# A change to a kernel

A Trainium2 kernel in Tile for eight cores. Each change is traced through the code before it is run; then its result is given, and at the end why.

## The inputs

From the reference program:

~~~python
D_MODEL = 1024
BATCH = 1
SEQ = 256
DEPTH = 2
HEAD_DIM = 64
ATT_WIDTH = D_MODEL // 2
ATT_HEADS = ATT_WIDTH // HEAD_DIM
SG_WIDTH = D_MODEL // 4
SG_GROUPS = 4
SG_GROUP_DIM = SG_WIDTH // SG_GROUPS
CONV_WIDTH = D_MODEL // 4
MIX_WIDTH = ATT_WIDTH + SG_WIDTH + CONV_WIDTH
Q_OFF = 0
K_OFF = Q_OFF + ATT_WIDTH
V_OFF = K_OFF + ATT_WIDTH
SGU_OFF = V_OFF + ATT_WIDTH
SGV_OFF = SGU_OFF + SG_WIDTH
CA_OFF = SGV_OFF + SG_WIDTH
CG_OFF = CA_OFF + CONV_WIDTH
IN_COLS = CG_OFF + CONV_WIDTH
MOBA_BLOCK = 256
MOBA_TOPK = 3
Q_CHUNK = 128
SG_CHUNK = 128
CONV_TAPS = 31
ROPE_THETA = 10000.0
N_EXPERTS = 16
N_EXPERT_GROUPS = 4
EXPERTS_PER_GROUP = N_EXPERTS // N_EXPERT_GROUPS
TOP_K = 2
D_EXPERT = D_MODEL // 2
LN_EPS = 1e-5
NEG = -1e30
DEEPNORM_ALPHA = (2.0 * DEPTH) ** 0.25
DEEPNORM_BETA = (8.0 * DEPTH) ** -0.25
kernel_name = "hymba_moba_gmlp_conformer_grouped_moe"
_drawn_inputs = setup_float32
def setup_float32(seed: int = 0) -> dict:
    key = jax.random.key(0)
    ks = jax.random.split(key, 24)
    f32 = jnp.float32
    nrm = lambda k, shape, sc: jax.random.normal(k, shape, f32) * sc
    gain = lambda k, shape: 1.0 + 0.02 * jax.random.normal(k, shape, f32)
    return {
        "x": jax.random.normal(ks[0], (BATCH, SEQ, D_MODEL), f32),
        "ln_in_g": gain(ks[1], (D_MODEL,)),
        "ln_in_b": nrm(ks[2], (D_MODEL,), 0.02),
        "w_in": nrm(ks[3], (DEPTH, D_MODEL, IN_COLS), D_MODEL ** -0.5),
        "w_out": nrm(ks[4], (DEPTH, MIX_WIDTH, D_MODEL), MIX_WIDTH ** -0.5 * DEEPNORM_BETA),
        "sg_ln_g": gain(ks[5], (DEPTH, SG_WIDTH)),
        "sg_ln_b": nrm(ks[6], (DEPTH, SG_WIDTH), 0.02),
        "sg_w": nrm(ks[7], (DEPTH, SG_GROUPS, SG_CHUNK, SG_CHUNK), SG_CHUNK ** -0.5),
        "sg_b": gain(ks[8], (DEPTH, SG_GROUPS, SG_CHUNK)),
        "conv_w": nrm(ks[9], (DEPTH, CONV_TAPS, CONV_WIDTH), CONV_TAPS ** -0.5),
        "conv_b": nrm(ks[10], (DEPTH, CONV_WIDTH), 0.02),
        "conv_ln_g": gain(ks[11], (DEPTH, CONV_WIDTH)),
        "conv_ln_b": nrm(ks[12], (DEPTH, CONV_WIDTH), 0.02),
        "ln_mix_g": gain(ks[13], (DEPTH, D_MODEL)),
        "ln_mix_b": nrm(ks[14], (DEPTH, D_MODEL), 0.02),
        "w_router": nrm(ks[15], (D_MODEL, N_EXPERTS), D_MODEL ** -0.5),
        "router_bias": nrm(ks[16], (N_EXPERTS,), 0.01),
        "w_gate": nrm(ks[17], (DEPTH, N_EXPERTS, D_MODEL, D_EXPERT), D_MODEL ** -0.5),
        "w_up": nrm(ks[18], (DEPTH, N_EXPERTS, D_MODEL, D_EXPERT), D_MODEL ** -0.5),
        "w_down": nrm(ks[19], (DEPTH, N_EXPERTS, D_EXPERT, D_MODEL), D_EXPERT ** -0.5 * DEEPNORM_BETA),
        "ln_ffn_g": gain(ks[20], (DEPTH, D_MODEL)),
        "ln_ffn_b": nrm(ks[21], (DEPTH, D_MODEL), 0.02),
    }
def setup_float32(seed=0):
    import zlib
    import numpy as np
    out = dict(_drawn_inputs(seed))
    spreads = {}
    factors = {'sg_ln_g': 14.596,
     'sg_ln_b': 17.202,
     'sg_b': 4.627,
     'conv_b': 3.012,
     'conv_ln_g': 4.413,
     'conv_ln_b': 8.0}
    for name, (base, spread) in spreads.items():
        noise = np.random.default_rng([zlib.crc32(name.encode()), seed]).standard_normal(out[name].shape)
        drawn = base * np.exp(spread * noise) if base else spread * noise
        out[name] = __import__('jax').numpy.asarray(drawn.astype(out[name].dtype))
    for name, factor in factors.items():
        out[name] = (out[name] * factor).astype(out[name].dtype)
    return out
def setup_inputs():
    return {k: jnp.asarray(v).astype(jnp.bfloat16) for k, v in setup_float32(0).items()}
~~~

## The kernel

This version passes the check below. Parts that the changes do not touch are left out, as marked.

~~~python
import numpy as np
import ml_dtypes
from concourse import mybir
import concourse.bass as bass
BF = mybir.dt.bfloat16
F32 = mybir.dt.float32
I32 = mybir.dt.int32
ALU = mybir.AluOpType
ACTF = mybir.ActivationFunctionType
AX = mybir.AxisListType
GROUPS = [list(range(8))]
ALL = ("core_a", "core_b", "hbm")
ALPHA = float((2.0 * 2) ** 0.25)
EPS = 1e-5
C_GELU = 0.7978845608028654
def input_shard_spec():
    return {
        "x": (None, ALL, None),
        "sg_w": (None, None, ("core_b", "hbm"), None),
        "sg_b": (None, None, ("core_b", "hbm")),
        "w_gate": (None, ALL, None, None),
        "w_up": (None, ALL, None, None),
        "w_down": (None, ALL, None, None),
    }
def _consts():
# ... lines 26 to 29 left out
    iota = np.tile(np.arange(1, 129, dtype=np.float32)[None, :], (128, 1))
    cmask = np.where(q[None, :] <= q[:, None], 0.0, -1e30).astype(np.float32)
    cb = np.concatenate([cmask, tri, iota], axis=1).astype(bf)
    inv = 10000.0 ** (-np.arange(32, dtype=np.float32) / 32)
    ang = np.arange(256, dtype=np.float32)[:, None] * inv[None, :]
# ... lines 35 to 37 left out
    s64 = np.concatenate([-sin, sin], 0)
    rope = np.concatenate(
        [np.concatenate([c64 * 0.125, c64], 0), np.concatenate([s64 * 0.125, s64], 0)], axis=1
    ).astype(np.float32)
    pid, t, hf, c, r, p = np.ogrid[:8, :32, :2, :2, :4, :16]
    m = (c == pid // 4) & (32 * r + 16 * hf + p <= 32 * (pid % 4) + t)
    return ident.astype(bf), cb, rope, m.reshape(256, 256).astype(np.float32).astype(bf)
def kernel(tc, ins, outs):
    nc = tc.nc
    id_np, cb_np, rope_np, tril_np = _consts()
    id_d = nc.inline_tensor(id_np, name="k_id")
    cb_d = nc.inline_tensor(cb_np, name="k_cb")
    rope_d = nc.inline_tensor(rope_np, name="k_rope")
    tril_d = nc.inline_tensor(tril_np, name="k_tril")
    pid = nc.partition_id()
# ... lines 53 to 59 left out
    ):
        V, S, G, T = nc.vector, nc.scalar, nc.gpsimd, nc.tensor
        def ps(shape, dt=F32):
            return pp.tile(shape, dt, name="ps", tag="ps")
        DEP = mybir.DependencyInfo(mybir.DependencyClass.Sync, mybir.DependencyReason.DATA)
        def load(out, in_, after=None):
            d = nc.sync.dma_start(out=out, in_=in_)
            if after is not None:
                tc.add_manual_dep(d.ins, after.ins.name, DEP, reason="load behind send")
            return d
        x_sb = ap.tile([32, 1024], BF, name="x_sb", tag="htm")
        load(x_sb[:], ins["x"][0])
        ident_ = cp.tile([128, 128], BF, name="ident")
        ident = ident_[:]
        load(ident, id_d[:, :])
        fill = cp.tile([128, 512], BF, name="fill")
        o1024, o256, ones = (fill[:, i * 128 : (i + 1) * 128] for i in range(3))
# ... lines 77 to 79 left out
        cb = cp.tile([128, 384], BF, name="cb")
        cmask, tri, iota = (cb[:, i * 128 : (i + 1) * 128] for i in range(3))
        pa0 = cp.tile([16, 128], BF, name="pa0")
        pb = cp.tile([124, 128], BF, name="pb")
        locs = {}
        def load_loc(l, parts, after=None):
            if l not in locs:
                locs[l] = wp.tile([128, 8, 1024], BF, name=f"loc{l}", tag="loc")
            w = ins["w_in"][l].rearrange("(k p) c -> p k c", p=128)
            for i in parts:
                load(locs[l][:, :, i * 256 : (i + 1) * 256], w[:, :, 1536 + i * 256 : 1792 + i * 256], after)
        qkvs = {}
        def load_qkv(l, parts, after=None):
            if l not in qkvs:
                qkvs[l] = tuple(wp.tile([128, 8, 2, 64], BF, name=f"{n}{l}", tag=n) for n in ("qk", "qs", "wv"))
            qk, qs, v = qkvs[l]
            w = ins["w_in"][l].rearrange("(k p) c -> p k c", p=128)
            for i in parts:
                load((qk[:, :, 0, :], qk[:, :, 1, :], v[:, :, 0, :])[i], w[:, :, bass.ds(pid * 64 + i * 512, 64)], after)
        def arrange_qkv(qkv, copy):
            qk, qs, v = qkv
            copy(qs[:, :, :, 0:32], qk[:, :, :, 32:64])
            copy(qs[:, :, :, 32:64], qk[:, :, :, 0:32])
            copy(v[:, :, 1, :], v[:, :, 0, :])
        wos = {}
        def load_out(l, parts, after=None):
            if l not in wos:
                wos[l] = wp.tile([128, 8, 1024], BF, name=f"wo{l}", tag="wo")
            w = ins["w_out"][l].rearrange("(k p) c -> p k c", p=128)
            for k, n in parts:
                load(wos[l][:, k : k + n, :], w[:, k : k + n, :], after)
        moe = {}
        def load_exp(l, nm, e, after=None, parts=((0, 4), (4, 4))):
            key = {"g": "w_gate", "u": "w_up", "d": "w_down"}[nm]
            shp = [128, 4, 1024] if nm == "d" else [128, 8, 512]
            if (l, nm, e) not in moe:
                moe[(l, nm, e)] = wp.tile(shp, BF, name=f"w{nm}{l}{e}", tag=f"wd{e}" if nm == "d" else f"w{nm}{l}{e}")
            w = moe[(l, nm, e)]
            src = ins[key][l, e].rearrange("(k p) f -> p k f", p=128)
            for b, n in parts:
                if nm == "d":
                    load(w[:, :, b * 128 : (b + n) * 128], src[:, :, b * 128 : (b + n) * 128], after)
                else:
                    load(w[:, b : b + n, :], src[:, b : b + n, :], after)
        load_loc(0, (2,))
        load(pa0[0:8, :], ins["ln_in_g"][:].rearrange("(r c) -> r c", c=128))
        load(pa0[8:16, :], ins["ln_in_b"][:].rearrange("(r c) -> r c", c=128))
        load(pb[:], ins["conv_w"][:, :, :].flatten().rearrange("(r c) -> r c", c=128))
        load_loc(0, (3,))
        paA = cp.tile([20, 128], BF, name="paA")
        paC = cp.tile([64, 128], BF, name="paC")
        rw = cp.tile([1, 272], BF, name="rw")
        wr_b = cp.tile([128, 8, 16], BF, name="wr_b")
        sgw = ap.tile([32, 2, 4, 128], BF, name="sgw", tag="fr1")
        tril = cp.tile([32, 256], BF, name="tril")
        rope = cp.tile([128, 2, 256], F32, name="rope")
        off = {}
        r = 0
        for n in ("sg_ln_g", "sg_ln_b", "conv_ln_g", "conv_ln_b", "conv_b", "ln_mix_g", "ln_mix_b", "ln_ffn_g", "ln_ffn_b"):
            off[n] = r
            r += 16 if n.startswith("ln") else 4
        nrow = r
        def load_rows(names, tr):
            for n in names:
                m = 16 if n.startswith("ln") else 4
                o = off[n]
                t_, o = (paA, o) if o < 20 else (paC, o - 20)
                dst = t_[o : o + m, :]
                load(dst, ins[n][:, :].flatten().rearrange("(r c) -> r c", c=128), tr)
        load_rows(("sg_ln_g", "sg_ln_b", "conv_ln_g", "conv_ln_b", "conv_b"), None)
        load(tril[:], tril_d[bass.ds(pid * 32, 32), :])
        epst = cp.tile([128, 2], F32, name="epst")
        G.memset(epst[:, 0:1], EPS)
        G.memset(epst[:, 1:2], 4 * EPS)
        S.preload_act_table_set("natural_log_exp_and_others")
        def bcast(apx, n):
            return apx.unsqueeze(1).to_broadcast([128, n, apx.shape[-1]])
        class Norm:
            def __init__(self, z, n, ones_ap, gb, nm, eps=0):
                self.z, self.n, self.o, self.nm, self.eps = z, n, ones_ap, nm, eps
                self.g, self.b = (a.unsqueeze(2).to_broadcast([128, n, 32]) for a in gb)
            def squares(self, a=slice(None)):
                if a.start in (None, 0):
                    self.zz = tp.tile([128, self.n, 2, 32], BF, name=f"zz{self.nm}")
                V.tensor_copy(self.zz[:, a, 0, :], self.z[:, a])
                if self.eps:
                    V.tensor_tensor(self.zz[:, a, 1, :], self.z[:, a], self.z[:, a], op=ALU.mult)
                else:
                    S.activation(self.zz[:, a, 1, :], self.z[:, a], ACTF.Square)
            def sums(self):
                self.st = ps([128, 64])
                for k in range(self.n):
                    T.matmul(self.st[:], self.o, self.zz[:, k].rearrange("p a t -> p (a t)"), start=(k == 0), stop=(k == self.n - 1))
            def var_sq(self):
                self.var = tp.tile([128, 32], F32, name=f"var{self.nm}")
                S.activation(self.var[:], self.st[:, 0:32], ACTF.Square)
            def var_sub(self):
                V.tensor_tensor(self.var[:], self.st[:, 32:64], self.var[:], op=ALU.subtract)
            def var_pow(self):
                S.activation(self.var[:], self.var[:], ACTF.Ln, bias=epst[:, self.eps : self.eps + 1])
                S.activation(self.var[:], self.var[:], ACTF.Exp, scale=-0.5)
            def rstd(self):
                self.var_sq()
                self.var_sub()
                self.var_pow()
            def center(self):
                self.d = tp.tile([128, self.n, 32], F32, name=f"d{self.nm}")
                V.tensor_tensor(self.d[:], self.z, bcast(self.st[:, 0:32], self.n), op=ALU.subtract)
                V.tensor_tensor(self.d[:], self.d[:], self.g, op=ALU.mult)
            def scale(self):
                return V.tensor_tensor(self.d[:], self.d[:], bcast(self.var[:], self.n), op=ALU.mult)
            def shift(self, out, eng=None):
                return (eng or V).tensor_tensor(out, self.d[:], self.b, op=ALU.add)
        def open_coll(stream, *dsts):
            ctx = tc.collective(replica_groups=GROUPS, shared_outs=[d[:] for d in dsts], sems=len(dsts), stream=stream)
            return ctx, ctx.__enter__(), dsts
        def send(opened, *pairs, **kw):
            ctx, cc, dsts = opened
            incs = [cc.remote_dma_broadcast_einops(d, s_, remote_sem=sem, **kw) for sem, (d, s_) in zip(cc.sems, pairs)]
            for sem, inc, dst in zip(cc.sems, incs, dsts):
                cc.wait_inc(sem, inc, acquire=[dst[:]])
            last = cc.last_trigger
            ctx.__exit__(None, None, None)
            return last
        def warm(n):
            w = ps([128, 512])
            for _ in range(n):
                T.matmul(w[:], ident, fill[:], start=True, stop=True)
        def split(dst_hi, dst_lo, src):
            V.tensor_copy(dst_hi, src)
            return V.tensor_tensor(dst_lo, src, dst_hi, op=ALU.subtract)
        cwT = cp.tile([128, 124], F32, name="cwT")
        def taps(l, h):
            return cwT[:, l * 62 : (l + 1) * 62].rearrange("p (j h) -> p h j", h=2)[:, h]
        def diag_pool(dg, l, h, begin, end):
            for j in range(begin, end, 4):
                m = min(4, end - j)
                G.tensor_tensor(
                    dg[:, h, j : j + m, :],
                    ident.unsqueeze(1).to_broadcast([128, m, 128]),
                    taps(l, h)[:, j : j + m].unsqueeze(2).to_broadcast([128, m, 128]),
                    op=ALU.mult,
                )
        def diag_dve(dg, l, h, begin):
            for j in range(begin, 31):
                V.tensor_scalar(dg[:, h, j, :], ident, taps(l, h)[:, j : j + 1], None, op0=ALU.mult)
        diag = wp.tile([128, 2, 31, 128], BF, name="dg0", tag="dg")
        Hp = cp.tile([128, 8, 8, 32], BF, name="Hp")
        opened = open_coll("Hp", Hp)
        pidw = cp.tile([1, 1], BF, name="pidw")
        V.tensor_copy(pidw[:], ident_[0:1, bass.ds(pid, 1)])
        pT0 = cp.tile([128, 16], F32, name="pT0")
# ... lines 232 to 234 left out
        h_own = ap.tile([128, 8, 32], F32, name="h_own0", tag="h_own")
        hb = ap.tile([128, 8, 32], BF, name="hb0", tag="hb")
        xz = ap.tile([128, 8, 32], F32, name="xz", tag="z")
        V.tensor_copy(xz[:], tx[:])
        ln = Norm(xz[:], 8, o1024, (pT0[:, 0:8], pT0[:, 8:16]), "8")
        ln.squares()
        ln.sums()
        ln.rstd()
        t = ps([128, 16], BF)
        T.transpose(t[:], pa0[:], ident[0:16, 0:16])
        V.tensor_copy(pT0[:], t[:])
        ln.center()
        t = ps([128, 124], BF)
        T.transpose(t[:], pb[:], ident[0:124, 0:124])
        V.tensor_scalar(cwT[:], t[:], 0.5, None, op0=ALU.mult)
        diag_pool(diag, 0, 0, 0, 8)
        warm(4)
        ln.scale()
        gate = ln.shift(hb[:])
        ln.shift(h_own[:])
        S.preload_act_table_set("exp_and_others")
        pT = cp.tile([128, 84], F32, name="pT")
        wrg = cp.tile([128, 2, 8, 16], F32, name="wrg")
        gwb = cp.tile([32, 2, 2, 16], F32, name="gwb")
        rbias = cp.tile([32, 16], F32, name="rbias")
        wsT = cp.tile([128, 2, 4, 2, 32], BF, name="wsT")
        nident = cp.tile([32, 32], F32, name="nident")
        def prm(name, l, n=8):
            return pT[:, off[name] + n * l : off[name] + n * l + n]
        def prepare_rows(pa, o, n):
            t = ps([128, 64], BF)
            T.transpose(t[:, 0:n], pa[:], ident[0:n, 0:n])
            V.tensor_copy(pT[:, o : o + n], t[:, 0:n])
        sgm = [ap.tile([32, 4, 256], BF, name=f"sgm{l}", tag=f"fs{l}") for l in range(2)]
        def prepare_mixer():
            sgv = sgw[:].rearrange("t l g (r h p) -> t (l g) h r p", h=2, p=16)
            for l in range(2):
                for h in range(2):
                    for c in range(2):
                        o = h * 128 + c * 64
                        G.tensor_tensor(
                            sgm[l][:, :, o : o + 64].rearrange("t a (r p) -> t a r p", p=16),
                            sgv[:, 4 * l : 4 * l + 4, h],
                            tril[:, o : o + 64].rearrange("t (r p) -> t r p", p=16).unsqueeze(1).to_broadcast([32, 4, 4, 16]),
                            op=ALU.mult,
                        )
        def mixer_rows(l):
            t = ps([128, 8, 32], BF)
            for a in range(4):
                for h in range(2):
                    T.transpose(t[:, a * 2 + h, :], sgm[l][:, a, h * 128 : (h + 1) * 128], ident[0:32, 0:32])
            S.activation(wsT[:, l], t[:].rearrange("p (g h) t -> p g h t", g=4), ACTF.Copy)
        onef = cp.tile([128, 32], F32, name="onef")
        wrx = cp.tile([128, 2, 8, 16], F32, name="wrx")
        def prepare_router(l):
            for w, nm in ((wrg, "ln_mix_g"), (wrx, "ln_mix_b")):
                G.tensor_tensor(w[:, l], wr_b[:], prm(nm, l).unsqueeze(2).to_broadcast([128, 8, 16]), op=ALU.mult)
        def router_rows(l):
            t = ps([32, 2, 8, 16])
            for i, w in enumerate((wrg, wrx)):
                T.matmul(t[:, i].rearrange("t k e -> t (k e)"), onef[:], w[:, l].rearrange("p k e -> p (k e)"), start=True, stop=True)
            if l == 0:
                t2 = ps([32, 16])
                T.matmul(t2[:], ones[0:1, 0:32], rw[:, 0:16], start=True, stop=True)
            def finish():
                V.tensor_reduce(gwb[:, l], t[:].rearrange("t a k e -> t a e k"), axis=AX.X, op=ALU.add)
                if l == 0:
                    V.tensor_copy(rbias[:], t2[:])
            return finish
        gr = cp.tile([128, 9, 2, 2, 32], BF, name="gr")
        def gather_h(opened, hb):
            return send(opened, (Hp[:].rearrange("p r k t -> p r (k t)"), hb[:].rearrange("p k t -> p (k t)")), repeat="R p f -> S p R f")
        for l in range(2):
            gather_h(opened, hb)
            if l == 0:
                load_qkv(0, (0, 1), gate)
                load_loc(0, (1,), gate)
                load_qkv(0, (2,), gate)
            else:
                load_loc(1, (0,), gate)
                load_exp(1, "g", 0, gate, ((0, 2),))
                arrange_qkv(qkvs[1], G.tensor_copy)
            qk, qs, wv = qkvs[l]
            loc = locs[l]
            hl = ap.tile([128, 8, 2, 32], BF, name="hl", tag="hl")
            S.activation(hl[:, :, 0, :], h_own[:], ACTF.Copy)
            V.tensor_tensor(hl[:, :, 1, :], h_own[:], hb[:], op=ALU.subtract)
            if l == 0:
                G.memset(gr[:, 0], 0.0)
                diag_pool(diag, 0, 0, 8, 24)
                for j in range(12):
                    S.activation(diag[:, 1, j, :], ident, ACTF.Copy, scale=taps(0, 1)[:, j : j + 1])
                diag_dve(diag, 0, 1, 15)
            uu = ap.tile([128, 2, 32], F32, name="uu", tag="uu")
            gsu = ap.tile([128, 2, 32], F32, name="gsu", tag="gsu")
            def gate_u(eng, src):
                eng.tensor_copy(uu[:], src[:, :, 1, :])
                eng.tensor_tensor(uu[:], uu[:], src[:, :, 0, :], op=ALU.add)
                eng.tensor_tensor(gsu[:], uu[:], uu[:], op=ALU.mult)
                yield
                gelu_poly(gsu, uu, eng)
                eng.tensor_scalar(gsu[:], gsu[:], -50.0, None, op0=ALU.max)
                yield
            def gate_u_exp():
                S.activation(gsu[:], gsu[:], ACTF.Exp, scale=-2.0 * C_GELU)
                yield
                S.activation(gsu[:], gsu[:], ACTF.Ln, bias=1.0)
                yield
                S.activation(gsu[:], gsu[:], ACTF.Exp, scale=-1.0)
                yield
            def own_cols(base, n):
                p = ps([128, n, 2, 32])
                for m in range(n):
                    for k in range(8):
                        T.matmul(p[:, m].rearrange("p a t -> p (a t)"), loc[:, k, base + m * 128 : base + (m + 1) * 128], hl[:, k].rearrange("p a t -> p (a t)"), start=(k == 0), stop=(k == 7))
                return p
            def join(nm, p, n):
                o = ap.tile([128, n, 32], F32, name=nm, tag=nm)
                V.tensor_copy(o[:], p[:, :, 1, :])
                V.tensor_tensor(o[:], o[:], p[:, :, 0, :], op=ALU.add)
                return o
            def gelu_poly(o, x, eng=V):
                eng.tensor_scalar(o[:], o[:], 0.044715, 1.0, op0=ALU.mult, op1=ALU.add)
                eng.tensor_tensor(o[:], o[:], x[:], op=ALU.mult)
            pga = own_cols(512, 4)
            if l == 0:
                warm(6)
            pvv = own_cols(256, 2)
            ga_ = join("ga_", pga, 4)
            tg = ap.tile([128, 2, 32], F32, name="tg", tag="tg")
            S.activation(tg[:], ga_[:, 2:4, :], ACTF.Tanh, scale=0.5)
            glu = ap.tile([128, 2, 32], F32, name="glu", tag="glu")
            V.scalar_tensor_tensor(glu[:], tg[:], 1.0, ga_[:, 0:2, :], op0=ALU.add, op1=ALU.mult)
            gs_ = ap.tile([128, 2, 2, 32], BF, name="gs_", tag="gs_")
            gate = split(gs_[:, :, 0, :], gs_[:, :, 1, :], glu[:])
            opened = open_coll("gr", gr)
            send(opened, (gr[:, 1:9].rearrange("p r a b t -> p r (a b t)"), gs_[:].rearrange("p a b t -> p (a b t)")), repeat="R p f -> S p R f")
            vv = join("vv", pvv, 2)
            gsv = ap.tile([128, 2, 32], F32, name="gsv", tag="gsv")
            S.activation(gsv[:], vv[:], ACTF.Square)
            if l == 0:
                load(rope[:], rope_d[:, :].rearrange("p (a t) -> p a t", a=2), gate)
                load(cb[:], cb_d[:, :], gate)
                load(sgw[:], ins["sg_w"][:, :, :, :].rearrange("l g t s -> t l g s"), gate)
                load_loc(0, (0,), gate)
                load_out(0, ((4, 2), (6, 2)), gate)
                load(rw[:, 16:272], ins["sg_b"][:, :, :].flatten().unsqueeze(0), gate)
                load(wr_b[:], ins["w_router"][:, :].rearrange("(k p) e -> p k e", p=128), gate)
                load_out(0, ((0, 1),), gate)
                load_rows(("ln_mix_g", "ln_mix_b", "ln_ffn_g", "ln_ffn_b"), gate)
                load(rw[:, 0:16], ins["router_bias"][:].unsqueeze(0), gate)
            else:
                load_out(1, ((0, 2), (2, 2), (4, 2), (7, 1)), gate)
            va = ap.tile([128, 2, 2, 256], BF, name="va", tag="fr0")
            opened = open_coll("va", va)
            gw = ap.tile([128, 2, 2, 64], BF, name="gw", tag="gw")
            if l == 0:
                diag_pool(diag, 0, 0, 24, 31)
            G.tensor_copy(gw[:, :, :, 32:64], gs_[:])
            if l == 0:
                diag_pool(diag, 0, 1, 12, 15)
                G.memset(onef[:], 1.0)
                G.tensor_scalar(nident[:], ident[0:32, 0:32], -1.0, None, op0=ALU.mult)
                prepare_mixer()
                arrange_qkv(qkvs[0], V.tensor_copy)
            gelu_poly(gsv, vv)
            S.activation(gsv[:], gsv[:], ACTF.Tanh, scale=C_GELU)
            S.preload_act_table_set("natural_log_exp_and_others")
            pqk = [ps([128, 256]) for _ in range(2)]
            for s_, w_ in ((0, qk), (1, qs)):
                for k in range(8):
                    T.matmul(pqk[s_][:], w_[:, k].rearrange("p a c -> p (a c)"), Hp[:, :, k, :], start=(k == 0), stop=(k == 7))
            gv = ap.tile([128, 2, 32], F32, name="gv", tag="gv")
            V.scalar_tensor_tensor(gv[:], gsv[:], 1.0, vv[:], op0=ALU.add, op1=ALU.mult)
            lnv = Norm(gv[:], 2, o256, (prm("sg_ln_g", l, 2), prm("sg_ln_b", l, 2)), "v", eps=1)
            lnv.squares()
            if l == 0:
                prepare_rows(paA, 0, 20)
            pv = ps([128, 256])
            for k in range(8):
                T.matmul(pv[:], wv[:, k].rearrange("p a c -> p (a c)"), Hp[:, :, k, :], start=(k == 0), stop=(k == 7))
            lnv.sums()
            lnv.var_sq()
            vT = ap.tile([128, 256], BF, name="vT", tag="vT")
            S.activation(vT[:], pv[:], ACTF.Copy)
            rt = ap.tile([128, 2, 256], F32, name="rt", tag="rt")
            for s_ in range(2):
                V.tensor_tensor(rt[:, s_, :], pqk[s_][:], rope[:, s_, :], op=ALU.mult)
            V.tensor_copy(gw[:, :, :, 0:32], gr[:, bass.ds(pid, 1)].rearrange("p o a b t -> p (o a) b t"))
            lnv.var_sub()
            lnv.var_pow()
            qT = ap.tile([64, 256], BF, name="qT", tag="qT")
            kT = ap.tile([64, 256], BF, name="kT", tag="kT")
            V.tensor_tensor(qT[:], rt[0:64, 0, :], rt[0:64, 1, :], op=ALU.add)
            V.tensor_tensor(kT[:], rt[64:128, 0, :], rt[64:128, 1, :], op=ALU.add)
            if l == 1:
                puu = own_cols(0, 2)
                pus = ap.tile([128, 2, 2, 32], F32, name="pus", tag="pus")
                S.activation(pus[:], puu[:], ACTF.Copy)
                for _ in gate_u(G, pus):
                    pass
            lnv.center()
            lnv.scale()
            cv = ps([128, 2, 2, 32])
            def conv(h, begin=0, end=31):
                for j in range(begin, end):
                    T.matmul(cv[:, h], diag[:, h, j, :], gw[:, h, :, 2 + j : 34 + j], start=(j == 0), stop=(j == 30))
            if l == 1:
                conv(0)
            sc = ps([128, 384])
            T.matmul(sc[:, 0:128], ident, cmask, start=True, stop=False)
            T.matmul(sc[:, 0:128], qT[:, 0:128], kT[:, 0:128], start=False, stop=True)
            T.matmul(sc[:, 256:384], ident, cmask, start=True, stop=False)
            T.matmul(sc[:, 256:384], qT[:, 128:256], kT[:, 128:256], start=False, stop=True)
            T.matmul(sc[:, 128:256], qT[:, 128:256], kT[:, 0:128], start=True, stop=True)
            conv(1 if l == 1 else 0)
            vn = ap.tile([128, 2, 32], F32, name="vn", tag="vn")
            lnv.shift(vn[:])
            vhl = ap.tile([128, 2, 2, 32], BF, name="vhl", tag="vhl")
            split(vhl[:, 0], vhl[:, 1], vn[:])
            nm = tp.tile([128, 2], F32, name="nm")
            V.tensor_reduce(nm[:, 0:1], sc[:, 0:128], axis=AX.X, op=ALU.max, negate=True)
            V.tensor_reduce(nm[:, 1:2], sc[:, 128:384], axis=AX.X, op=ALU.max, negate=True)
            P = ap.tile([128, 384], BF, name="P", tag="P")
            sm = tp.tile([128, 2], F32, name="sm")
# ... lines 460 to 462 left out
            for a in range(2):
                T.transpose(pvt[:, a, :], vT[:, a * 128 : (a + 1) * 128], ident)
            vtp = ps([32, 2, 256], BF)
            for a in range(2):
                for h in range(2):
                    T.transpose(vtp[:, a, h * 128 : (h + 1) * 128], vhl[:, a, h, :], ident)
            def conv_norm():
                zc = ap.tile([128, 2, 32], F32, name="zc", tag="zc")
                V.tensor_tensor(zc[:], cv[:, :, 0, :], prm("conv_b", l, 2).unsqueeze(2).to_broadcast([128, 2, 32]), op=ALU.add)
                V.tensor_tensor(zc[:], cv[:, :, 1, :], zc[:], op=ALU.add)
                lnc = Norm(zc[:], 2, o256, (prm("conv_ln_g", l, 2), prm("conv_ln_b", l, 2)), "c")
                lnc.squares()
                return lnc
            gexp = gate_u_exp()
            vd = ap.tile([128, 2, 128], BF, name="vd", tag="vd")
            if l == 1:
                next(gexp)
                lnc = conv_norm()
                lnc.sums()
                next(gexp)
            vh = ap.tile([32, 2, 256], BF, name="vh", tag="vh")
            gate = V.tensor_copy(vh[:], vtp[:])
            rc = tp.tile([128, 2], F32, name="rc")
# ... lines 486 to 489 left out
            yr = ap.tile([128, 8, 32], BF, name="yr", tag="yr")
            opened = open_coll("yr", yr)
            if l == 0:
                load_out(0, ((1, 1), (2, 2)), gate)
            else:
                load_exp(1, "g", 0, gate, ((2, 4),))
            if l == 1:
                lnc.var_sq()
                next(gexp)
                S.activation(vd[:], pvt[:], ACTF.Copy)
                lnc.var_sub()
                lnc.var_pow()
            else:
                S.activation(vd[:], pvt[:], ACTF.Copy)
                mixer_rows(0)
                conv(1)
            ptp = ps([128, 384], BF)
            for i in range(3):
                T.transpose(ptp[:, i * 128 : (i + 1) * 128], P[:, i * 128 : (i + 1) * 128], ident)
            if l == 0:
                puu = own_cols(0, 2)
                lnc = conv_norm()
                lnc.sums()
            PT = ap.tile([128, 384], BF, name="PT", tag="PT")
            V.tensor_copy(PT[:], ptp[:])
            yp = ps([128, 256])
            T.matmul(yp[:, 0:128], vd[:, 0, :], PT[:, 0:128], start=True, stop=True)
            T.matmul(yp[:, 128:256], vd[:, 0, :], PT[:, 128:256], start=True, stop=False)
# ... lines 518 to 522 left out
            ya = ap.tile([128, 8, 32], BF, name="ya", tag="ya")
# ... lines 524 to 528 left out
            Ht = ap.tile([128, 2, 1024], BF, name="Ht", tag="Ht")
            Hg = ap.tile([128, 2, 16], BF, name="Hg", tag="Hg")
            opened = open_coll("Ht", Ht, Hg)
            if l == 1:
                G.tensor_tensor(gsu[:], gsu[:], uu[:], op=ALU.mult)
            load_exp(l, "g", 0, gate, ((6, 2),) if l else ((0, 4), (4, 4)))
            load_exp(l, "u", 0, gate)
            load_exp(l, "g", 1, gate)
            load_exp(l, "u", 1, gate, ((0, 4), (4, 2)) if l else ((0, 4),))
            lnc.center()
            if l == 0:
                next(gup)
# ... lines 541 to 544 left out
            for g in range(4):
                for i in range(4):
                    T.matmul(pmo[g], va[:, i // 2, i % 2, g * 64 : (g + 1) * 64], wsT[:, l, g, i // 2, :], start=False, stop=(i == 3), skip_group_check=True)
            warm(2)
            yh = ap.tile([128, 4, 2, 32], BF, name="yh", tag="yh")
            ysf = ap.tile([128, 2, 32], F32, name="ysf", tag="ysf")
            lnc.scale()
            hc = ap.tile([128, 2, 32], F32, name="hc", tag="hc")
            lnc.shift(hc[:])
            th = ap.tile([128, 2, 32], F32, name="th", tag="th")
            S.activation(th[:], hc[:], ACTF.Exp, scale=-1.0)
            if l == 0:
# ... lines 557 to 561 left out
                diag = wp.tile([128, 2, 31, 128], BF, name="dg1", tag="dg")
                diag_pool(diag, 1, 0, 0, 12)
            V.tensor_scalar(th[:], th[:], 1.0, None, op0=ALU.add)
            V.reciprocal(th[:], th[:])
            V.tensor_tensor(th[:], th[:], hc[:], op=ALU.mult)
# ... lines 567 to 572 left out
            yt = ap.tile([128, 4, 32], BF, name="yt", tag="yt")
# ... lines 574 to 587 left out
            z = ap.tile([128, 8, 32], F32, name="z", tag="z")
            V.scalar_tensor_tensor(z[:], h_own[:], ALPHA, mx[:, :, 0, :], op0=ALU.mult, op1=ALU.add)
            V.tensor_tensor(z[:], z[:], mx[:, :, 1, :], op=ALU.add)
            h_mid = ap.tile([128, 8, 32], F32, name="h_mid", tag="h_mid")
            hmb = ap.tile([128, 8, 32], BF, name="hmb", tag="hb")
# ... lines 593 to 596 left out
            if l == 0:
                router_pe()
            ln.sums()
            pr = ps([32, 16])
            for k in range(8):
                T.matmul(pr[:], z[:, k, :], wrg[:, l, k, :], start=(k == 0), stop=(k == 7))
            junk = tp.tile([32, 32], F32, name="junk")
            mt = tp.tile([32, 2], F32, name="mt")
            lg = tp.tile([32, 16], F32, name="lg")
            ln.rstd()
            V.scalar_tensor_tensor(junk[:], ln.st[0:32, 0:32], 1.0, ident[0:32, 0:32], op0=ALU.mult, op1=ALU.mult, accum_out=mt[:, 0:1])
            ln.center()
            V.scalar_tensor_tensor(lg[:], gwb[:, l, 0, :], mt[:, 0:1], pr[:], op0=ALU.mult, op1=ALU.subtract)
            V.scalar_tensor_tensor(junk[:], ln.var[0:32, :], 1.0, nident[:], op0=ALU.mult, op1=ALU.mult, accum_out=mt[:, 1:2])
            htm = ap.tile([32, 1024], BF, name="htm", tag="htm")
            htg = ap.tile([32, 16], BF, name="htg", tag="htg")
            def half(h, eng):
                a = slice(4 * h, 4 * h + 4)
                eng.tensor_tensor(ln.d[:, a], ln.d[:, a], bcast(ln.var[:], 4), op=ALU.mult)
                yield
                eng.tensor_tensor(hmb[:, a], ln.d[:, a], ln.b[:, a], op=ALU.add)
                t_ = ps([32, 512], BF)
                for k in range(4):
                    T.transpose(t_[:, k * 128 : (k + 1) * 128], hmb[:, 4 * h + k, :], ident)
                S.activation(htm[:, 512 * h : 512 * h + 512], t_[:], ACTF.Copy)
                yield
            h0, h1 = half(0, V), half(1, G)
            next(h0)
            V.scalar_tensor_tensor(lg[:], lg[:], mt[:, 1:2], gwb[:, l, 1, :], op0=ALU.mult, op1=ALU.add)
            sg = tp.tile([32, 16], F32, name="sg")
            bi = tp.tile([32, 16], F32, name="bi")
            S.activation(sg[:], lg[:], ACTF.Exp, scale=-1.0)
            next(h0)
            V.tensor_scalar(sg[:], sg[:], 1.0, None, op0=ALU.add)
            next(h1)
            V.reciprocal(sg[:], sg[:])
            next(h1)
            if l == 0:
                router_pe = router_rows(1)
            warm(8 if l else 6)
            S.preload_act_table_set("exp_and_others")
            V.tensor_tensor(bi[:], sg[:], rbias[:], op=ALU.add)
            b4 = bi[:].rearrange("p (g e) -> p g e", e=4)
            pr6 = tp.tile([32, 4, 6], F32, name="pr6")
            b22 = bi[:].rearrange("p (g a b) -> p g a b", a=2, b=2)
            V.tensor_tensor(pr6[:, :, 0:2], b4[:, :, 0:2], b4[:, :, 2:4], op=ALU.add)
            V.tensor_tensor(pr6[:, :, 2:4], b22[:, :, :, 0], b22[:, :, :, 1], op=ALU.add)
            V.tensor_tensor(pr6[:, :, 4:5], b4[:, :, 0:1], b4[:, :, 3:4], op=ALU.add)
            V.tensor_tensor(pr6[:, :, 5:6], b4[:, :, 1:2], b4[:, :, 2:3], op=ALU.add)
            gs = tp.tile([32, 4], F32, name="gs")
            V.tensor_reduce(gs[:], pr6[:], axis=AX.X, op=ALU.max)
            gm = tp.tile([32, 1], F32, name="gm")
            V.tensor_reduce(gm[:], gs[:], axis=AX.X, op=ALU.max)
            pen = tp.tile([32, 4], F32, name="pen")
            V.tensor_scalar(pen[:], gs[:], gm[:], -1e9, op0=ALU.is_lt, op1=ALU.mult)
            mb = tp.tile([32, 16], F32, name="mb")
            V.tensor_tensor(mb[:].rearrange("p (g e) -> p g e", e=4), b4, pen[:].unsqueeze(2).to_broadcast([32, 4, 4]), op=ALU.add)
            m8 = tp.tile([32, 8], F32, name="m8")
            V.max(out=m8[:], in_=mb[:])
            ga = tp.tile([32, 16], F32, name="ga")
            gsum = tp.tile([32, 1], F32, name="gsum")
# ... lines 658 to 661 left out
            fr = [ap.tile([128, 8, 128], BF, name=f"fr{h}", tag=f"fr{h}") for h in range(2)]
            opened = open_coll("fr", *fr)
            load_exp(l, "u", 1, gate, ((6, 2),) if l else ((4, 4),))
            for i in range(2):
                for e in range(2):
                    load_exp(l, "d", e, gate, ((4 * i, 4),))
            if l == 0:
                load_loc(1, (2, 3), gate)
                load_qkv(1, (0,), gate)
            ln.shift(h_mid[:])
            if l == 0:
                router_pe()
            if l == 0:
                mixer_rows(1)
                diag_pool(diag, 1, 0, 12, 31)
                diag_pool(diag, 1, 1, 0, 31)
            gall = Hg[:, :, bass.ds(pid * 2, 2)]
            mk = tp.tile([128, 2, 2], BF, name="mk")
            V.tensor_scalar(mk[:], gall, 0.0, None, op0=ALU.not_equal)
            gsel = tp.tile([128, 2, 2], F32, name="gsel")
# ... lines 682 to 685 left out
            pos = tp.tile([128, 4], F32, name="pos")
            V.scalar_tensor_tensor(pos[:], pp_[:].rearrange("p c e -> p (c e)"), 1.0, mk[:].rearrange("p c e -> p (c e)"), op0=ALU.add, op1=ALU.mult)
            pcnt = ps([1, 2])
            T.matmul(pcnt[:], ones[:, 0:1], mk[:, 0, :], start=True, stop=False)
            T.matmul(pcnt[:], ones[:, 0:1], mk[:, 1, :], start=False, stop=True)
            warm(1)
            cnt = tp.tile([1, 1], I32, name="cnt")
            def gather(p):
                ps_ = pos
                if p:
                    ps_ = tp.tile([128, 4], F32, name="posp")
                    V.tensor_scalar(ps_[:], pos[:], -64.0 * p, None, op0=ALU.add)
                Sl = ap.tile([128, 2, 2, 64], BF, name="Sl", tag=f"Sl{min(p, 1)}")
                V.tensor_tensor(
# ... lines 700 to 706 left out
                X = ap.tile([128, 8, 128], BF, name="X", tag=f"X{min(p, 1)}")
                for q in range(4):
# ... lines 709 to 712 left out
                    if q % 2 == 0:
                        V.tensor_copy(X[:, 2 * q : 2 * q + 2, :], pX[:])
                    else:
                        S.activation(X[:, 2 * q : 2 * q + 2, :], pX[:], ACTF.Copy)
                return Sl, X
            fs = [ap.tile([128, 8, 4, 32], BF, name=f"fs{h}", tag=f"fs{h}") for h in range(2)]
            po = [None] * 4
            def expert_pass(p, gathered, last):
                Sl, X = gathered
                acts = ap.tile([128, 2, 4, 64], BF, name="acts", tag="acts")
                Sg = ap.tile([128, 2, 2, 64], BF, name="Sg", tag="Sg")
# ... lines 724 to 729 left out
                for e in range(2):
                    pg, pu = (ps([128, 4, 64]) for _ in range(2))
                    for q_, w_ in ((pg, moe[(l, "g", e)]), (pu, moe[(l, "u", e)])):
                        for k in range(8):
                            for m in range(4):
                                T.matmul(q_[:, m, :], w_[:, k, m * 128 : (m + 1) * 128], X[:, k, e * 64 : (e + 1) * 64], start=(k == 0 and m == 0), stop=(k == 7), skip_group_check=True)
                    tt = tp.tile([128, 4, 64], F32, name="tt")
                    S.activation(tt[:], pg[:], ACTF.Tanh, scale=0.5)
                    V.scalar_tensor_tensor(tt[:], tt[:], 1.0, pg[:], op0=ALU.add, op1=ALU.mult)
                    V.tensor_tensor(acts[:, e], tt[:], pu[:], op=ALU.mult)
                if last:
                    S.preload_act_table_set("natural_log_exp_and_others")
                SgT = ap.tile([128, 256], BF, name="SgT", tag="SgT")
# ... lines 743 to 746 left out
                Y = ap.tile([128, 1024], BF, name="Y", tag="rt")
                for n in range(4):
# ... lines 749 to 753 left out
                    if n % 2 == 0:
                        V.tensor_copy(o, pY[:])
                    else:
                        S.activation(o, pY[:], ACTF.Copy)
                for j in range(4):
# ... lines 759 to 764 left out
            ET = mybir.EngineType
            moe_engines = (ET.PE, ET.Activation, ET.DVE)
            nmax = nc.values_load(cnt[0:1, 0:1], engines=moe_engines, min_val=0, max_val=256)
            def experts(npass):
                for p in range(npass):
                    expert_pass(p, gather(p) if p else first, p == npass - 1)
                for j in range(4):
                    src = po[j][:].rearrange("p d (s t) -> p s d t", s=8)
                    o = fs[j // 2][:, :, 2 * (j % 2) : 2 * (j % 2) + 2, :]
                    if j % 2 == 0:
                        V.tensor_copy(o, src)
                    else:
                        S.activation(o, src, ACTF.Copy)
# ... lines 778 to 790 left out
            z2 = ap.tile([128, 8, 32], F32, name="z2", tag="z")
            h_own = ap.tile([128, 8, 32], F32, name="h_own", tag="h_own")
            hb = ap.tile([128, 8, 32], BF, name="hb", tag="hb")
# ... lines 794 to 797 left out
            fsum = tp.tile([128, 4, 32], F32, name="fsum")
# ... lines 799 to 813 left out
        for h in range(2):
# ... lines 815 to 817 left out
            ots.append(ap.tile([32, 512], BF, name=f"ot{h}", tag=f"ot{h}"))
# ... lines 819 to 824 left out
            ogs.append(wp.tile([32, 8, 512], BF, name=f"og{h}", tag=("wo", "loc")[h]))
# ... lines 826 to 832 left out
~~~

## The check

Each version is built for the chip and then run in the instruction-level simulator with its race detector on. The run must end, and the outputs must be finite and agree with the reference within bounds. A version can fail by a data race, a semaphore race, a deadlock, NaN or inf, wrong values, a read of memory that it has not written, or a refusal by the build. The simulator fills memory that was never written with NaN and refuses most reads of bytes that still belong to an earlier tile. Tile gives a tile its slot at its first write; tiles of one tag take their slots in the order in which the code first writes them, while other ready work may be reordered; a deadlock over slots is found when the kernel is built.

## Change 1, to the kernel above

~~~diff
--- before.py
+++ after.py
@@ -100,6 +100,8 @@
             qk, qs, v = qkv
             copy(qs[:, :, :, 0:32], qk[:, :, :, 32:64])
             copy(qs[:, :, :, 32:64], qk[:, :, :, 0:32])
+        def double_v(qkv, copy):
+            qk, qs, v = qkv
             copy(v[:, :, 1, :], v[:, :, 0, :])
         wos = {}
         def load_out(l, parts, after=None):
@@ -126,6 +128,7 @@
         load(pa0[8:16, :], ins["ln_in_b"][:].rearrange("(r c) -> r c", c=128))
         load(pb[:], ins["conv_w"][:, :, :].flatten().rearrange("(r c) -> r c", c=128))
         load_loc(0, (3,))
+        load_qkv(0, (0, 1))
         paA = cp.tile([20, 128], BF, name="paA")
         paC = cp.tile([64, 128], BF, name="paC")
         rw = cp.tile([1, 272], BF, name="rw")
@@ -307,13 +310,16 @@
         for l in range(2):
             gather_h(opened, hb)
             if l == 0:
-                load_qkv(0, (0, 1), gate)
                 load_loc(0, (1,), gate)
+                load(rope[:], rope_d[:, :].rearrange("p (a t) -> p a t", a=2), gate)
                 load_qkv(0, (2,), gate)
+                load(cb[:], cb_d[:, :], gate)
+                load(sgw[:], ins["sg_w"][:, :, :, :].rearrange("l g t s -> t l g s"), gate)
             else:
                 load_loc(1, (0,), gate)
                 load_exp(1, "g", 0, gate, ((0, 2),))
                 arrange_qkv(qkvs[1], G.tensor_copy)
+                double_v(qkvs[1], G.tensor_copy)
             qk, qs, wv = qkvs[l]
             loc = locs[l]
             hl = ap.tile([128, 8, 2, 32], BF, name="hl", tag="hl")
@@ -322,9 +328,10 @@
             if l == 0:
                 G.memset(gr[:, 0], 0.0)
                 diag_pool(diag, 0, 0, 8, 24)
-                for j in range(12):
+                for j in range(9):
                     S.activation(diag[:, 1, j, :], ident, ACTF.Copy, scale=taps(0, 1)[:, j : j + 1])
-                diag_dve(diag, 0, 1, 15)
+                diag_dve(diag, 0, 1, 19)
+                arrange_qkv(qkvs[0], V.tensor_copy)
             uu = ap.tile([128, 2, 32], F32, name="uu", tag="uu")
             gsu = ap.tile([128, 2, 32], F32, name="gsu", tag="gsu")
             def gate_u(eng, src):
@@ -357,9 +364,25 @@
                 eng.tensor_scalar(o[:], o[:], 0.044715, 1.0, op0=ALU.mult, op1=ALU.add)
                 eng.tensor_tensor(o[:], o[:], x[:], op=ALU.mult)
             pga = own_cols(512, 4)
-            if l == 0:
-                warm(6)
+            pqk = [ps([128, 256]) for _ in range(2)]
+            def proj_qk(s_):
+                w_ = (qk, qs)[s_]
+                for k in range(8):
+                    T.matmul(pqk[s_][:], w_[:, k].rearrange("p a c -> p (a c)"), Hp[:, :, k, :], start=(k == 0), stop=(k == 7))
+            if l == 0:
+                proj_qk(0)
             pvv = own_cols(256, 2)
+            if l == 1:
+                proj_qk(0)
+            proj_qk(1)
+            rt = ap.tile([128, 2, 256], F32, name="rt", tag="rt")
+            def rotate(s_):
+                V.tensor_tensor(rt[:, s_, :], pqk[s_][:], rope[:, s_, :], op=ALU.mult)
+            qT = ap.tile([64, 256], BF, name="qT", tag="qT")
+            kT = ap.tile([64, 256], BF, name="kT", tag="kT")
+            def add_qk():
+                V.tensor_tensor(qT[:], rt[0:64, 0, :], rt[0:64, 1, :], op=ALU.add)
+                V.tensor_tensor(kT[:], rt[64:128, 0, :], rt[64:128, 1, :], op=ALU.add)
             ga_ = join("ga_", pga, 4)
             tg = ap.tile([128, 2, 32], F32, name="tg", tag="tg")
             S.activation(tg[:], ga_[:, 2:4, :], ACTF.Tanh, scale=0.5)
@@ -369,13 +392,12 @@
             gate = split(gs_[:, :, 0, :], gs_[:, :, 1, :], glu[:])
             opened = open_coll("gr", gr)
             send(opened, (gr[:, 1:9].rearrange("p r a b t -> p r (a b t)"), gs_[:].rearrange("p a b t -> p (a b t)")), repeat="R p f -> S p R f")
+            if l == 0:
+                rotate(0)
             vv = join("vv", pvv, 2)
             gsv = ap.tile([128, 2, 32], F32, name="gsv", tag="gsv")
             S.activation(gsv[:], vv[:], ACTF.Square)
             if l == 0:
-                load(rope[:], rope_d[:, :].rearrange("p (a t) -> p a t", a=2), gate)
-                load(cb[:], cb_d[:, :], gate)
-                load(sgw[:], ins["sg_w"][:, :, :, :].rearrange("l g t s -> t l g s"), gate)
                 load_loc(0, (0,), gate)
                 load_out(0, ((4, 2), (6, 2)), gate)
                 load(rw[:, 16:272], ins["sg_b"][:, :, :].flatten().unsqueeze(0), gate)
@@ -392,18 +414,14 @@
                 diag_pool(diag, 0, 0, 24, 31)
             G.tensor_copy(gw[:, :, :, 32:64], gs_[:])
             if l == 0:
-                diag_pool(diag, 0, 1, 12, 15)
+                diag_pool(diag, 0, 1, 9, 19)
                 G.memset(onef[:], 1.0)
                 G.tensor_scalar(nident[:], ident[0:32, 0:32], -1.0, None, op0=ALU.mult)
                 prepare_mixer()
-                arrange_qkv(qkvs[0], V.tensor_copy)
             gelu_poly(gsv, vv)
             S.activation(gsv[:], gsv[:], ACTF.Tanh, scale=C_GELU)
             S.preload_act_table_set("natural_log_exp_and_others")
-            pqk = [ps([128, 256]) for _ in range(2)]
-            for s_, w_ in ((0, qk), (1, qs)):
-                for k in range(8):
-                    T.matmul(pqk[s_][:], w_[:, k].rearrange("p a c -> p (a c)"), Hp[:, :, k, :], start=(k == 0), stop=(k == 7))
+            rotate(1 if l == 0 else 0)
             gv = ap.tile([128, 2, 32], F32, name="gv", tag="gv")
             V.scalar_tensor_tensor(gv[:], gsv[:], 1.0, vv[:], op0=ALU.add, op1=ALU.mult)
             lnv = Norm(gv[:], 2, o256, (prm("sg_ln_g", l, 2), prm("sg_ln_b", l, 2)), "v", eps=1)
@@ -411,29 +429,32 @@
             if l == 0:
                 prepare_rows(paA, 0, 20)
             pv = ps([128, 256])
+            if l == 0:
+                lnv.sums()
             for k in range(8):
                 T.matmul(pv[:], wv[:, k].rearrange("p a c -> p (a c)"), Hp[:, :, k, :], start=(k == 0), stop=(k == 7))
-            lnv.sums()
+            if l == 1:
+                lnv.sums()
             lnv.var_sq()
             vT = ap.tile([128, 256], BF, name="vT", tag="vT")
             S.activation(vT[:], pv[:], ACTF.Copy)
-            rt = ap.tile([128, 2, 256], F32, name="rt", tag="rt")
-            for s_ in range(2):
-                V.tensor_tensor(rt[:, s_, :], pqk[s_][:], rope[:, s_, :], op=ALU.mult)
+            if l == 0:
+                add_qk()
+                double_v(qkvs[0], V.tensor_copy)
+            else:
+                rotate(1)
             V.tensor_copy(gw[:, :, :, 0:32], gr[:, bass.ds(pid, 1)].rearrange("p o a b t -> p (o a) b t"))
             lnv.var_sub()
             lnv.var_pow()
-            qT = ap.tile([64, 256], BF, name="qT", tag="qT")
-            kT = ap.tile([64, 256], BF, name="kT", tag="kT")
-            V.tensor_tensor(qT[:], rt[0:64, 0, :], rt[0:64, 1, :], op=ALU.add)
-            V.tensor_tensor(kT[:], rt[64:128, 0, :], rt[64:128, 1, :], op=ALU.add)
+            lnv.center()
+            if l == 1:
+                add_qk()
             if l == 1:
                 puu = own_cols(0, 2)
                 pus = ap.tile([128, 2, 2, 32], F32, name="pus", tag="pus")
                 S.activation(pus[:], puu[:], ACTF.Copy)
                 for _ in gate_u(G, pus):
                     pass
-            lnv.center()
             lnv.scale()
             cv = ps([128, 2, 2, 32])
             def conv(h, begin=0, end=31):
@@ -447,7 +468,8 @@
             T.matmul(sc[:, 256:384], ident, cmask, start=True, stop=False)
             T.matmul(sc[:, 256:384], qT[:, 128:256], kT[:, 128:256], start=False, stop=True)
             T.matmul(sc[:, 128:256], qT[:, 128:256], kT[:, 0:128], start=True, stop=True)
-            conv(1 if l == 1 else 0)
+            if l == 1:
+                conv(1)
             vn = ap.tile([128, 2, 32], F32, name="vn", tag="vn")
             lnv.shift(vn[:])
             vhl = ap.tile([128, 2, 2, 32], BF, name="vhl", tag="vhl")
@@ -466,6 +488,8 @@
             for a in range(2):
                 for h in range(2):
                     T.transpose(vtp[:, a, h * 128 : (h + 1) * 128], vhl[:, a, h, :], ident)
+            if l == 0:
+                conv(0)
             def conv_norm():
                 zc = ap.tile([128, 2, 32], F32, name="zc", tag="zc")
                 V.tensor_tensor(zc[:], cv[:, :, 0, :], prm("conv_b", l, 2).unsqueeze(2).to_broadcast([128, 2, 32]), op=ALU.add)
@@ -501,13 +525,13 @@
                 lnc.var_pow()
             else:
                 S.activation(vd[:], pvt[:], ACTF.Copy)
-                mixer_rows(0)
                 conv(1)
             ptp = ps([128, 384], BF)
             for i in range(3):
                 T.transpose(ptp[:, i * 128 : (i + 1) * 128], P[:, i * 128 : (i + 1) * 128], ident)
             if l == 0:
                 puu = own_cols(0, 2)
+                mixer_rows(0)
                 lnc = conv_norm()
                 lnc.sums()
             PT = ap.tile([128, 384], BF, name="PT", tag="PT")
~~~

### Trace

1. The diff, hunk by hunk.
 - `arrange_qkv` loses its last copy. That copy moves into the new `double_v`, which writes `v[:, :, 1, :]`.
 - `load_qkv(0, (0, 1))` moves to the start, with no `after`. It fills half 0 of `qk` and half 1 of `qk`.
 - The loads of `rope`, `cb` and `sgw` move up, behind the first `gate`. Layer 1 calls `double_v(qkvs[1], G.tensor_copy)` right after arranging.
 - Diagonal blocks of half 1 in layer 0: ScalarE `range(9)`, VectorE from 19, and later GpSimd 9 to 19. `arrange_qkv(qkvs[0], V.tensor_copy)` moves up to here.
 - `warm(6)` goes. `pqk` (two PSUM tiles of tag `ps`), `proj_qk`, `rt`, `rotate`, `qT`, `kT` and `add_qk` are set up around `own_cols`.
 - `rotate(0)` for layer 0 follows the `gr` send. The old loads, the old arranging and the old projection loop go, and `rotate(1 if l == 0 else 0)` is added.
 - `lnv.sums()` goes before the `pv` matmuls in layer 0 and stays after them in layer 1. Behind `vT`, layer 0 gets `add_qk()` and `double_v(qkvs[0], V.tensor_copy)`, and layer 1 gets `rotate(1)`. `lnv.center()` moves up.
 - `conv(0)` of layer 0 moves behind the `vtp` transposes, and `mixer_rows(0)` moves behind `own_cols(0, 2)`.

2. Diagonal coverage. Half 1 in layer 0: ScalarE writes j = 0..8. `diag_pool(diag, 0, 1, 9, 19)` runs j = 9, 13, 17 with m = 4, 4, 2, so it writes 9..18. `diag_dve` writes 19..30. That makes 31 blocks, no gap and no overlap. Half 0 keeps 0..8, 8..24 and 24..31. All are written before `conv(0)` and `conv(1)` read them in code. This closes.

3. Are `qk` and `qs` complete when the earlier projections read them? `proj_qk(0)` reads `qk[:, k]`, both halves, written by the two early loads. `proj_qk(1)` reads `qs`, 64 columns in each of two halves. `copy(qs[:, :, :, 0:32], qk[:, :, :, 32:64])` and its twin cover all 64, and in layer 0 they now stand before `own_cols`. `pid` is defined before the early load. `Hp` is acquired in `gather_h`'s `wait_inc` before either projection. This closes.

4. `rope` is read by `rotate(0)` and its load now stands earlier, in the first branch, so the read has a writer ahead of it. `sgw` is read by `prepare_mixer`, later. `cb` supplies `cmask`, read at `sc`. All three are on the SP queue, and Tile supplies the waits on completion. This closes.

5. PSUM slots. In layer 0 the first writes now run `pga`, `pqk[0]`, `pvv`, `pqk[1]`, the transpose in `prepare_rows`, `lnv.st`, `pv`. Can `pqk` held longer block a later tile? Before `pv`, V has `join` of `pga`, `rotate(0)`, `join` of `pvv`, `rotate(1)`; none of these reads needs `pv` or later. `st` lives to `lnv.center()`, which needs `prm`, from `prepare_rows` ahead of it. In layer 1, `rotate(1)` stands before `own_cols(0, 2)`. The slot count is in a left-out line, but no printed release depends on a later tile's write, apart from ones already ahead in code. No cycle is visible.

6. Now `wv`. Its tile is `[128, 8, 2, 64]`. The load fills only `v[:, :, 0, :]`: 8 × 64 values per partition. Index 1 of the third axis was filled by the line now in `double_v`. Who calls it in layer 0 before the first read? The calls are `double_v(qkvs[1], G.tensor_copy)` in the `else` branch, which is layer 1, and `double_v(qkvs[0], V.tensor_copy)` inside `if l == 0:` after `S.activation(vT[:], pv[:], ACTF.Copy)`.

7. The reader is `T.matmul(pv[:], wv[:, k].rearrange("p a c -> p (a c)"), Hp[:, :, k, :], ...)`. For k = 0 the stationary operand spans 128 columns: 0..63 from `wv[:, 0, 0, :]` and 64..127 from `wv[:, 0, 1, :]`. k = 4 and k = 7 have the same shape. In program order all eight stand before `double_v(qkvs[0], ...)`. Could Tile move the copy ahead? Its write overlaps bytes that the earlier matmuls read, so it is recorded as write-after-read and must follow them. The reordering of ready work cannot rescue it.

8. Might those bytes hold something valid anyway? `qkvs[0]` is the first tile of tag `wv`, and no printed line writes index 1 of it earlier; the arranging call of layer 0 touches only `qs`. So each of the eight matmuls reads 64 columns × 128 partitions never written, which the simulator fills with NaN. `pv` partitions 64..127 would take NaN, `vT` copies all 128 partitions, and `vd` and `yp` follow. The read itself is the first fault. Layer 1 is sound: its doubling precedes its matmuls.

9. Remaining places. `conv(0)` then `conv(1)` in layer 0 open groups in one bank one after the other, half 0 finished (j = 30) before half 1 starts. The Trainium skill's PSUM page says a `first_mm` clears bits, not data, so half 0's finished sums survive. `mixer_rows(0)` writes `wsT` before the `pmo` matmuls. `rt` shares tag `rt` with `Y` of layer 0, which ends before layer 1's `rotate(0)`. `lnv.center()` reads `st` and `pT` only, both written. These close.

10. The decisive fault is on every schedule: in layer 0 the value projection consumes the second half of `wv` before `double_v` produces it. The forecast is a read of never-written memory at the `pv` matmuls; NaN downstream is its consequence.

Verdict before the run: it reads memory that it has not written, or goes out of bounds (chance of passing: 2 in 100).

### Result

The version read memory that it had not written, or went out of bounds.

~~~text
concourse.bass_interp.WorkerFailure: Worker process crashed during simulation: 1 (exit code 1), 2 (exit code 1), 3 (exit code 1), 4 (exit code 1), 5 (exit code 1), 6 (exit code 1), 7 (exit code 1), 8 (exit code 1)
Worker 1 raised RuntimeError: Attempt to read data for sbuf tensor wv0_137 (id: 15) accessed memory that's partially uninitialized
(The other workers' errors are in this exception's `raised`, and on stderr.)
~~~

## Trying a fix

Steps 6 to 8 found this fault. The message's `wv0_137` is layer 0's `wv0`, "partially uninitialized" its unwritten index 1, and workers 1 to 8 all run the same order. Doubling must stand before the `pv` matmuls; placing it after `lnv.sums()` keeps the split from `arrange_qkv`.

~~~diff
--- before.py
+++ after.py
@@ -432,4 +432,5 @@
             if l == 0:
                 lnv.sums()
+                double_v(qkvs[0], V.tensor_copy)
             for k in range(8):
                 T.matmul(pv[:], wv[:, k].rearrange("p a c -> p (a c)"), Hp[:, :, k, :], start=(k == 0), stop=(k == 7))
@@ -441,5 +442,4 @@
             if l == 0:
                 add_qk()
-                double_v(qkvs[0], V.tensor_copy)
             else:
                 rotate(1)
~~~

The copy now precedes all eight reads of `wv`, and its source comes from `load_qkv(0, (2,), gate)`, which depends on nothing later, so no wait can close a cycle. It takes no new tile, and the order of PSUM first writes stays as in the version that built. What remains is a second fault that the crash hid, such as a race around the moved projections or loads; none shows in the printed lines. Chance of passing: 88 in 100.

The patched version passed the check.

The run confirms the cause and bears out the forecast; the patched version was not run on a chip. The patch cures the fault: the copy now produces what the `pv` matmuls read. It gives up only the copy's place behind `vT`, so those matmuls wait for it; `double_v` stays apart from `arrange_qkv`. Right after `prepare_rows(paA, 0, 20)` is another place for the call.

## Why change 1 failed

The check's statement gives the rule: a version can fail by a read of memory that it has not written. In the kernel before the change, the undivided `arrange_qkv(qkvs[0], V.tensor_copy)` stood ahead of the projections and so protected the same `pv` line. A chip would be harmed too (not run): the matmul would take leftover SBUF contents as weights for `pv` partitions 64..127, which `vT` copies on.

The trace in hindsight. The forecast before the first run was right. Steps 6 and 7 decided it, and both hold.

Step 8 holds. The NaN that it follows into `pv`, `vT`, `vd` and `yp` was not reached, because the run stopped at the read, as the same step's "The read itself is the first fault" has it.

Step 9 is false in "`lnv.center()` reads `st` and `pT` only". `center` subtracts from `self.z`, so it reads `gv` as well. The conclusion stands, because `V.scalar_tensor_tensor(gv[:], ...)` writes `gv` ahead of it.

Step 5 left the slot count to a line not printed. Since the simulation began, the build found no slot deadlock in the failing version, and the patched version passed with the same PSUM tiles. That pass also settles for the simulator the conv order in step 9 and the diagonal split in step 2. No second fault showed.

To carry over. When a helper that fills several tiles is split so that one copy can run later, find for each call site the first read of the bytes that copy fills, at the operand's full width, and check that the new call precedes it in code.
